# A change to a kernel

A Trainium2 kernel in raw Bass. Each change is traced through the code before it is run; then its result is given, and at the end why.

## The inputs

From the reference program:

~~~python
D_MODEL = 2048
BATCH = 1
SEQ = 256
DEPTH = 1
CHUNK = 64
PLE_DIM = 256
EPS = 1e-6
ATT_HEAD_DIM = 64
ATT_WIDTH = D_MODEL // 2
ATT_HEADS = ATT_WIDTH // ATT_HEAD_DIM
BAND_CHUNKS = 9
MAX_REL_DIST = 256
GLA_HEADS = 4
GLA_WIDTH = D_MODEL // 2
GLA_DV = GLA_WIDTH // GLA_HEADS
GLA_KEY_WIDTH = GLA_WIDTH // 2
GLA_DK = GLA_KEY_WIDTH // GLA_HEADS
GLA_GATE_RANK = 16
GLA_GATE_TAU = 16.0
MIX_WIDTH = ATT_WIDTH + GLA_WIDTH
IN_SPLITS = (ATT_WIDTH, ATT_WIDTH, ATT_WIDTH,
             GLA_KEY_WIDTH, GLA_KEY_WIDTH,
             GLA_WIDTH, GLA_WIDTH,
             GLA_GATE_RANK)
IN_PROJ_WIDTH = sum(IN_SPLITS)
D_FF = 5632
CONV_WIDTH = 3
HEAD_DIM = 64
A_Q_HEADS = 16
A_KV_HEADS = 4
A_GROUP = A_Q_HEADS // A_KV_HEADS
WINDOW = 128
B_HEADS = 16
BLOCK = 128
D_FF_2 = ((8 * D_MODEL // 3 + 255) // 256) * 256
A_Q_W = A_Q_HEADS * HEAD_DIM
A_KV_W = A_KV_HEADS * HEAD_DIM
B_W = B_HEADS * HEAD_DIM
IN_WIDTH = sum(IN_SPLITS_2)
_drawn_inputs = setup_inputs
def setup_inputs(seed=0):
    out = dict(first_inputs(seed))
    for name, value in second_inputs(seed + 1).items():
        if name != "x":
            out[name + "_2"] = value
    return out
def setup_inputs(seed=0):
    import zlib
    import numpy as np
    out = dict(_drawn_inputs(seed))
    spreads = {}
    factors = {'b_ffn_conv': 3.537,
     'norm_ple_w': 6.219,
     'norm_mix_g_2': 5.25,
     'sink_logits_2': 34.841,
     'norm_ffn_g_2': 4.071,
     'norm_final_g_2': 7.633}
    for name, (base, spread) in spreads.items():
        noise = np.random.default_rng([zlib.crc32(name.encode()), seed]).standard_normal(out[name].shape)
        drawn = base * np.exp(spread * noise) if base else spread * noise
        out[name] = __import__('jax').numpy.asarray(drawn.astype(out[name].dtype))
    for name, factor in factors.items():
        out[name] = (out[name] * factor).astype(out[name].dtype)
    return out
~~~

## The kernel

This version passes the check below. Parts that the changes do not touch are left out, as marked.

~~~python
from collections import namedtuple
from contextlib import ExitStack
import concourse.bass as bass
from concourse import mybir
F32 = mybir.dt.float32
F32R = mybir.dt.float32r
ACT = mybir.ActivationFunctionType
ALU = mybir.AluOpType
AXX = mybir.AxisListType.X
P = 128
T = 256
TB = T // P
# ... lines 13 to 16 left out
RING = 4
# ... lines 18 to 54 left out
C_UP2 = C_OUT2 + D // NT * 8
C_DOWN2 = C_UP2 + 2 * FF // NT * 8
A_IN1 = 1
A_OUT1 = A_IN1 + 6
A_UP1 = A_OUT1 + 2
A_DOWN1 = A_UP1 + 22
A_PROJ = A_DOWN1
A_PLE = A_PROJ + 2
A_IN2 = A_PLE + 2
A_BR = (A_IN2 + 9, A_IN2 + 8)
A_OUT2 = (A_BR[0] + 4, A_BR[1] + 4)
A_UP2 = (A_OUT2[0] + 2, A_OUT2[1] + 2)
A_DOWN2 = (A_UP2[0] + 11, A_UP2[1] + 11)
G_X1 = 0
G_Y1 = G_X1 + 8
G_F1 = G_Y1 + 4
G_P = G_F1 + 8
G_PLE = G_P + 1
G_X2 = G_PLE + 8
G_M2 = G_X2 + 8
G_F2 = G_M2 + 8
X_PLE, X_NORM = 0, 4
N_IN1, N_F1, N_PLE, N_END1, N_IN2, N_F2, N_END2 = range(7)
QG_COL, KG_COL, VG_COL = 0, GLA_KW, 2 * GLA_KW
QK_TILES = (4, 6, 7, 9)
V_TILES = (5, 8)
R_TILES = (10, 11)
GATE_SLOT, UP_SLOT, LOG_SLOT, DECAY_SLOT, GTURN_SLOT = 12, 15, 18, 24, 28
STATE_SLOT, ATTN_SLOT, OUT_SLOT, ROOT_SLOT = 33, 37, 41, 45
BAND_SLOTS = (51, 55, 59, 63, 70, 74, 83, 87)
SILU_SLOT = 91
W_TILE, S_TILE, IN2_TILES = 3, 9, 17
WINDOW_SLOTS = tuple(range(6, 38, 4))
STICK_TURN = 40
STICK_SLOTS = tuple(range(2, 34, 4))
TURN_IN, WEIGHTS, WEIGH = -2, 3, 4
TRIANGLE, STICK_WEIGH = 3, 4
def pair_at(starts, s):
    return starts.index(s) if s in starts else None
def banks(p):
    return 2 * (p % 2), 2 * (p % 2) + 1
def landed(n):
    return sum(2 if m < C_OUT1 and (m - C_IN1) // 8 in QK_TILES else 1 for m in range(n % RING, n + 1, RING))
def q_col(h):
    return QK_TILES[h // 4] * NT + h % 4 * HD
def k_col(h):
    return q_col(h) + NT // 2
def v_col(h):
    return V_TILES[h // 8] * NT + h % 8 * HD
Quad = namedtuple("Quad", "n half step j seven entry loads reused slots emptied rounded summed split opens ends")
def quads(stages, slots, between):
    made, loads, multiplied, rounded, summed, split = [], [0] * ENTRIES, 0, 0, 0, 0
    for first_half, orders, entry_of, at_end in stages:
        if made:
            multiplied, rounded, summed, split = [n + more for n, more in zip((multiplied, rounded, summed, split), between)]
        filled, at, behind = [0] * slots, 0, [0] * ENTRIES
        for half, order in enumerate(orders):
            sevens = [i for i, (_, seven) in enumerate(order) if seven]
            for i, (j, seven) in enumerate(order):
                places, emptied, e = [], [], entry_of(half * len(order) + i)
                if at_end and half == len(orders) - 1 and i == len(order) - 1:
                    at = slots - 4
                for size in ((3, 4) if seven else (4,)):
                    at = 0 if at + size > slots else at
                    places.append(at)
                    emptied.append(max(filled[at:at + size]))
                    for k in range(size):
                        filled[at + k] = multiplied + (k + 1 if seven else 2 * (k // 2 + 1))
                    multiplied += size
                    at += size
                loads[e] += 1
                group = sevens if seven else (0, len(order) - 1)
                made.append(Quad(len(made), first_half + half, i, j, seven, e, loads[e], behind[e], places, emptied,
                                 rounded, summed, split, i == group[0], i == group[-1]))
                behind[e] = split + 1
                rounded, split = rounded + (3 if seven else 1), split + (3 if seven else 1)
                summed += 3 if seven else 0
    return made
def multiplied_by(n):
    return sum(7 if q.seven else 4 for q in QUADS[:n + 1]) + (UP_BETWEEN[0] if n >= 2 * PER_HALF else 0)
# ... lines 135 to 141 stand in the diff
    if UP_SEVENS[it] == 1:
        return [(0, j) for j in (1, 2, 3, 4)] + [(0, 0), (1, 0)] + [(0, j) for j in (5, 6, 7)] + [(1, j) for j in range(1, 8)]
    return ([(0, j) for j in (2, 3, 4, 5)] + [(0, 0), (1, 0), (0, 6), (1, 2), (0, 1), (1, 1), (0, 7)]
            + [(1, j) for j in range(3, 8)])
def sevens_of(it):
    return [i for i in (4, 8) if i // 4 <= UP_SEVENS[it]]
def gate_whole(it):
    return (8, 9, 11)[UP_SEVENS[it]]
def sevens_ahead(it):
    return sum(UP_SEVENS[:it])
def merges_ahead(it):
    return 8 * len([n for n in UP_SEVENS[:it] if n])
def turned_bank(it):
    return 2 if any(UP_SEVENS[it + 1:it + 2]) else 0
ACT_STEPS = 5
SLOTS, ENTRIES = 11, 3
SUM_J = 9
PER_HALF = FKT // 2
EARLY, LATE = "8878787878787878787888", "8887878787878787878788"
ORDERS = [order_of(pattern, range(SUM_J), range(SUM_J, PER_HALF)) for pattern in (EARLY, LATE)]
UP_BETWEEN = (sum(UP_SEVENS), 1 + 2 * sum(UP_SEVENS), ACT_STEPS + 3 * sum(UP_SEVENS), 1 + 2 * sum(UP_SEVENS))
QUADS = quads(((0, (ORDERS[1], ORDERS[0]), lambda n: (0, 0, 1)[n] if n < 3 else (0, 2, 1)[n % 3], True),
               (2, (ORDERS[0], ORDERS[0]), lambda n: n if n < 2 else (2, 1, 0)[n % 3], False)), SLOTS, UP_BETWEEN)
QUADS1, QUADS2 = QUADS[:2 * PER_HALF], QUADS[2 * PER_HALF:]
LAST = QUADS1[-1]
UP_USED, UP_ROUNDED, UP_SUMMED, UP_SPLIT = multiplied_by(LAST.n), LAST.rounded + 1, LAST.summed, LAST.split + 1
UP_COPIED, UP_MERGED = 2, 16
SUM_ITS1, SUM_ITS2 = 5, 5
PIN_J = 13
SUM_GROUPS = (range(0, 1), range(1, 2), range(2, 5), range(5, SUM_J))
SCORES_FREE = 3 * P
SINK_FREE = SCORES_FREE + 4
NEG = -1e30
MASKED = -3e38
def pair(v, p):
    return v[p] if isinstance(v, tuple) else v
def two_blocks_kernel(nc, x, p, norm_mix_w, w_in, rel_bias, w_gate_up, b_gate, gla_norm_w, w_out, norm_ffn_w,
                      w_up, w_conv, b_conv, w_down, norm_ple_w, w_ple_gate, w_ple_proj, final_w,
                      norm_mix_g2, w_in2, sinks, w_bra, w_brb, w_out2, norm_ffn_g2, w_up2, w_down2, final_g2, out):
    ctx = ExitStack()
    with ctx:
        def sem(name):
            return ctx.enter_context(nc.semaphore(name))
        place = [nc.sbuf_base + (-nc.sbuf_base) % 64]
        def sb(name, shape, dt=F32, at=None):
            size = 4
            for n in shape[1:]:
                size *= n
            size += -size % 64
            if at is None:
                at = place[0]
                place[0] += size
            else:
                ends.append(at + size)
            return nc.alloc_sbuf_tensor_at(name, shape, dt, offset=at)
        ends = []
        vec = sb("vec", [P, 6 * KT + 4 * 2 * FKT])
        ss = sb("ss", [P, TB, 5])
        ssum = sb("ssum", [P, TB])
        nw = vec[:, 0:6 * KT].rearrange("p (n k) -> p n k", k=KT)
        cw = vec[:, 6 * KT:].rearrange("p (n k) -> p n k", k=2 * FKT)
        place[0] += -place[0] % 2048
        X = sb("X", [P, TB, D])
        stationary = place[0]
        A = sb("A", [P, KT, 2, T], F32R)
        AH, AL = A[:, :, 0, :], A[:, :, 1, :]
        WR = sb("WR", [P, RING, CHUNK_KT, NT])
        WH = sb("WH", [P, RING, CHUNK_KT, NT], F32R)
        WL = sb("WL", [P, RING, CHUNK_KT, NT], F32R)
        junk = sb("junk", [P, NT])
        ident = sb("ident", [P, P])
        neg_tri = sb("neg_tri", [P, P])
        neg_ones = sb("neg_ones", [P, P])
        neg_mask = sb("neg_mask", [P, P])
        smean = sb("smean", [P, TB])
        sroot = sb("sroot", [P, TB])
        inv = sb("inv", [P, 7, TB])
        base = place[0] + (-place[0]) % 512
        assert stationary % 2048 == 0 and base % 512 == 0
        P1 = sb("P1", [P, TB, R_TILES[0] * NT], at=base)
# ... lines 222 to 347 left out
        w_loaded = [sem(f"w_loaded{s}") for s in range(RING)]
        hi_done, lo_done, chunk_used = sem("hi_done"), sem("lo_done"), sem("chunk_used")
# ... lines 350 to 402 left out
        q_hi, q_sum, q_lo, q_used = sem("q_hi"), sem("q_sum"), sem("q_lo"), sem("q_used")
# ... lines 404 to 426 left out
        def sums_landed(q):
            n = [q.j in group for group in SUM_GROUPS].index(True)
# ... lines 429 to 443 left out
        def four(t, n):
            return t[:, n % RING:n % RING + 2].rearrange("p s k n -> p (s k) n")
# ... lines 446 to 453 left out
        def _(sp):
            def load(w, kt, cols, base, j, it=None, per=0):
                n = base + j
                first = it is None and n < RING
                at = n if it is None else n + per * it
                if not first:
                    sp.wait_ge(hi_done, at - RING + 1)
                    sp.wait_ge(lo_done, at - RING + 1)
                sp.dma_start(WR[:, n % RING], rows(w, kt, cols)).then_inc(w_loaded[n % RING], 16)
            def load_narrow(w, kt, cols, base, j, it, per):
                n = base + j
                sp.wait_ge(hi_done, n + per * it - RING + 1)
                sp.wait_ge(lo_done, n + per * it - RING + 1)
                sp.dma_start(WR[:, n % RING].rearrange("p a (b n) -> p (a b) n", n=T),
                             w[kt * P:(kt + 4) * P, cols].rearrange("(a p) n -> p a n", p=P)
                             ).then_inc(w_loaded[n % RING], 16)
            def tile(w, col, nk, base, j0, it=None, per=0, kt0=0):
                for q in range(nk // CHUNK_KT):
                    load(w, kt0 + CHUNK_KT * q, bass.ds(col, NT), base, j0 + q, it, per)
            def plain(w, base, n0, n1):
                with sp.Fori(n0, n1) as n:
                    tile(w, n * NT, KT, base, 0, n, 8)
            def load_x(n):
                cols = slice(n * T, (n + 1) * T)
                sp.dma_start(X[:, :, cols], x[:, cols].rearrange("(a p) n -> p a n", p=P)).then_inc(x_in[n], 16)
            load_x(0)
            sp.dma_start(WR[:, 0, 1], w_in[P:2 * P, QG1:QG1 + NT]).then_inc(w_loaded[0], 16)
            for n in range(1, KT // CHUNK_KT):
                load_x(n)
                load(w_in, CHUNK_KT * n, slice(QG1, QG1 + NT), C_IN1, n)
            def queries_and_keys(n, i):
                for q in range(KT // CHUNK_KT):
                    j = C_IN1 + 8 * n + q
                    sp.wait_ge(hi_done, j - RING + 1)
                    sp.wait_ge(lo_done, j - RING + 1)
                    for t, col in enumerate((QA1, KA1)):
                        cols = slice(col + i * (NT // 2), col + (i + 1) * (NT // 2))
                        sp.dma_start(WR[:, j % RING, :, t * (NT // 2):(t + 1) * (NT // 2)],
                                     rows(w_in, CHUNK_KT * q, cols)).then_inc(w_loaded[j % RING], 16)
            for n in range(1, GATE1 // NT):
                if n in QK_TILES:
                    queries_and_keys(n, QK_TILES.index(n))
                else:
                    col = (VA1 + V_TILES.index(n) * NT if n in V_TILES else
                           RG1 + R_TILES.index(n) * NT if n in R_TILES else QG1 + n * NT)
                    tile(w_in, col, KT, C_IN1 + 8 * n, 0)
            plain(w_out, C_OUT1, 0, D // NT)
            with sp.Fori(0, FF // NT) as n:
                for half in range(2):
                    for part in range(2):
                        for q in range(4):
                            load_narrow(w_up, 4 * q, bass.ds(n * NT + (part * FF + half * T), T), C_UP1,
                                        8 * half + 4 * part + q, n, 16)
            def load_sums(q):
                sp.dma_start(STA[:, q.j].rearrange("p h n -> p (h n)").bitcast(F32), sums_out[q.half // 2][q.j]
                             ).then_inc(sums_landed(q)[0], 16)
            def load_raw(w, q):
                if q.reused:
                    sp.wait_ge(q_lo, q.reused)
                sp.dma_start(raw_of(q)[:], rows(w, 2 * q.j, summed_columns(q.half, 0, 2))).then_inc(raw_in[q.entry], 16)
            sp.wait_ge(sums_stored, 16 * SUM_J)
            for q in QUADS1:
                if q.n == 2:
                    sp.wait_ge(chunk_used, C_DOWN1)
                if q.n == 4:
                    sp.wait_ge(h_lo, 1 + 2 * (FF // NT))
                load_raw(w_down, q)
                if 2 <= q.n < SUM_J + 2:
                    load_sums([s for s in QUADS1 if s.seven][q.n - 2])
                if q.half == 1 and q.step == 12:
                    sp.wait_ge(q_used, multiplied_by(PER_HALF + 8))
                    for n in range(2):
                        sp.wait_ge(hi_done, C_PROJ + n - RING + 1)
                        sp.wait_ge(lo_done, C_PROJ + n - RING + 1)
                        sp.dma_start(PWR[:, n], rows(w_ple_proj, 0, slice(n * NT, (n + 1) * NT))
                                     ).then_inc(w_loaded[n], 16)
            sp.wait_ge(q_used, multiplied_by(QUADS1[-2].n))
            for n in range(2, D // NT):
                load(w_ple_proj, 0, bass.ds(n * NT, NT), C_PROJ, n)
            plain(w_ple_gate, C_PLE, 0, D // NT)
            plain(w_in2, C_IN2, 0, 8704 // NT)
            with sp.Fori(0, D // NT) as n:
                tile(w_bra, n * NT, KT // 2, C_BR, 0, n, 8)
                tile(w_brb, n * NT, KT // 2, C_BR, 4, n, 8)
            plain(w_out2, C_OUT2, 0, D // NT)
            for it in range(FF // NT):
                for i, (a, j) in enumerate(up_order(it)):
                    load(w_up2, 2 * j, slice(a * FF + it * NT, a * FF + (it + 1) * NT), C_UP2 + 16 * it, i)
            sp.wait_ge(sums_stored, 16 * (SUM_J + SUM_ITS2))
            for q in QUADS2:
                n = q.n - QUADS2[0].n
                if n == 0:
                    sp.wait_ge(hi_done, C_DOWN2 - RING + 1)
                elif n == 1:
                    sp.wait_ge(hi_done, C_DOWN2 - 2)
                    sp.wait_ge(lo_done, C_DOWN2 - 2)
                if n == 3:
                    sp.wait_ge(hb_turned, 2 * (FF // NT))
                load_raw(w_down2, q)
                if n == 2:
                    sp.wait_ge(chunk_used, C_DOWN2)
                if 2 <= n < SUM_J + 2:
                    load_sums([s for s in QUADS2 if s.seven][n - 2])
            for ready, cols in ((scaled_act, slice(0, 2 * NT)), (scaled_dve, slice(2 * NT, D))):
                sp.wait_ge(ready, 2)
                sp.dma_start(out[0:P, cols], X[:, 0, cols]).then_inc(out_done, 16)
            for n, ready, count in ((0, scaled_act, 3), (3, scaled_dve, 3), (1, scaled_act, 4), (2, scaled_dve, 4)):
                sp.wait_ge(ready, count)
                sp.dma_start(out[P:T, n * NT:(n + 1) * NT], X[:, 1, n * NT:(n + 1) * NT]).then_inc(out_done, 16)
            sp.wait_ge(out_done, 16 * 6)
        @block.gpsimd
        def _(pool):
            pool.memset(ident[:], 0.0).then_inc(mask_step, 1)
            pool.wait_ge(mask_step, 1)
            pool.affine_select(out=ident[:], in_=ident[:], compare_op=ALU.not_equal, fill=1.0, base=0,
                               pattern=[[-1, P]], channel_multiplier=1).then_inc(masks, 1)
            pool.memset(tri_le[:], 1.0 / TAU).then_inc(mask_step, 1)
            pool.memset(tri_gt[:], 1.0 / TAU).then_inc(mask_step, 1)
            pool.memset(neg_tri[:], -1.0).then_inc(mask_step, 1)
            pool.memset(neg_mask[:], 0.0).then_inc(mask_step, 1)
            pool.wait_ge(mask_step, 5)
            pool.affine_select(out=neg_tri[:], in_=neg_tri[:], compare_op=ALU.is_ge, fill=0.0, base=0,
                               pattern=[[-1, P]], channel_multiplier=1).then_inc(masks, 1)
            pool.affine_select(out=neg_mask[:], in_=neg_mask[:], compare_op=ALU.is_ge, fill=NEG, base=-1,
                               pattern=[[1, P]], channel_multiplier=-1).then_inc(masks, 1)
            pool.affine_select(out=tri_le[:], in_=tri_le[:], compare_op=ALU.is_ge, fill=0.0, base=0,
                               pattern=[[1, P]], channel_multiplier=-1).then_inc(mask_step, 1)
            pool.affine_select(out=tri_gt[:], in_=tri_gt[:], compare_op=ALU.is_ge, fill=0.0, base=-1,
                               pattern=[[-1, P]], channel_multiplier=1).then_inc(mask_step, 1)
            pool.wait_ge(x_in[2], 16)
            for n, w in enumerate((norm_ffn_w, norm_ple_w, norm_mix_g2, norm_ffn_g2, final_w)):
                pool.dma_start(norm_rows[(n + 1) * KT:(n + 2) * KT, :], by_row(w)).then_inc(norms_in, 16)
            pool.dma_start(norm_rows[6 * KT:, :], by_row(gla_norm_w)).then_inc(norms_in, 16)
            for tap in range(3):
                pool.dma_start(conv_rows[:, tap], by_row(w_conv[tap])).then_inc(convs_in, 16)
            pool.dma_start(conv_rows[:, 3], by_row(b_conv)).then_inc(convs_in, 16)
            pool.wait_ge(mask_step, 7)
            pool.memset(tri_le[0:LOOK, LOOK:P], 0.0).then_inc(masks, 1)
            pool.memset(tri_gt[LOOK:P, 0:LOOK], 0.0).then_inc(masks, 1)
            pool.wait_ge(chunk_used, 3)
            pool.dma_start(WG[:], w_in[:, GATE1:GATE1 + RANK].rearrange("(k p) n -> p k n", p=P)).then_inc(gate_in, 16)
            for copy in range(6):
                pool.dma_start(wgu[copy * RANK:(copy + 1) * RANK, :], w_gate_up).then_inc(gla_in, 16)
            pool.dma_start(bgb[:], b_gate.partition_broadcast(P)).then_inc(gla_in, 16)
            pool.wait_ge(masks, 5)
            pool.memset(AT[:], 0.0).then_inc(at_zero, 1)
            for n in range(4):
                pool.wait_ge(chunk_used, 20 + 5 * n)
                heads = slice(4 * n, 4 * n + 4)
                pool.dma_start(BIAS[:, heads, :], bass.AP(tensor=rel_bias.tensor, offset=1 + 4 * n * (2 * MAX_REL + 1),
                                                          ap=[[1, P], [2 * MAX_REL + 1, 4], [1, 3 * P]])
                               ).then_inc(bias_in, 16)
            pool.wait_ge(at_zero, 1)
            pool.wait_ge(at_copied, 1)
            pool.affine_select(out=AT[:], in_=AT[:], compare_op=ALU.is_ge, fill=0.0, base=0,
                               pattern=[[0, TB * GLA_HEADS], [1, P]], channel_multiplier=-1).then_inc(at_masked, 1)
            pool.wait_ge(bias_in, 64)
            pool.memset(BIAS[0:LOOK, :, P:P + LOOK], MASKED).then_inc(bias_masked, 1)
            pool.wait_ge(inv_row_done, 1)
            for n in range(4 * (FF // NT)):
                pool.wait_ge(acc_free[n % 2], A_UP1 + n // 2 + 1)
                pool.tensor_tensor(U[:, n % 2], U[:, n % 2], wide(inv_row[:], [P, 2, T]), ALU.mult).then_inc(u_ready, 1)
                if n % 2 == 0 and 0 < n <= 2 * SUM_J:
                    j = n // 2 - 1
                    pool.wait_ge(sums_lo, j + 1)
                    if j:
                        pool.wait_ge(sums_stored, 16 * j)
                    pool.dma_start(sums_out[0][j], TRR[:, j % 2, 0:6 * P].bitcast(F32)).then_inc(sums_stored, 16)
            pool.wait_ge(q_used, multiplied_by([q.n for q in QUADS1 if q.j == PIN_J + 2][-1]))
            pool.dma_start(pin[:], p.rearrange("(a p) n -> p a n", p=P)).then_inc(p_fw_in, 16)
# ... lines 624 to 649 left out
        def _(pe):
            def chunk(H, L, kt, base, j, a, first, last, it=None, per=0, into=acc):
# ... lines 652 to 654 left out
                for k in range(CHUNK_KT):
# ... lines 656 to 659 left out
                    for tb in range(TB):
                        cols = slice(tb * P, (tb + 1) * P)
                        o, s = into[:, a, tb, :] if into is acc else into[:, tb, :], n % RING
# ... lines 663 to 903 left out
            def narrow_tile(j0, a, count, it=None, between=None):
                pe.wait_ge(acc_free[a], count if it is None else count + 2 * it)
                for q in range(4):
                    n = C_UP1 + j0 + q
                    pe.wait_ge(lo_done, (n if it is None else n + 16 * it) + 1)
                    high = WH[:, n % RING].rearrange("p a (b n) -> p (a b) n", n=T)
                    low = WL[:, n % RING].rearrange("p a (b n) -> p (a b) n", n=T)
# ... lines 911 to 1183 left out
            def with_sevens(it):
                order, places, turn_last = up_order(it), sevens_of(it), turn_h(it - 1, it == 1)
                pe.wait_ge(acc_free[0], A_UP2[0] + it)
                for i, (a, j) in enumerate(order):
                    if i in places:
                        s = places.index(i)
                        gate_up_seven(it, i, j, sevens_ahead(it) + s, s == 0, i == places[-1])
# ... lines 1191 to 1193 left out
            for it in range(1, FF // NT):
                if UP_SEVENS[it]:
# ... lines 1196 to 1221 left out
        def _(act):
            def hi(base, js, it=None, per=0):
                for j in js:
# ... lines 1225 to 1228 left out
                    act.wait_ge(w_loaded[n % RING], 16 * landed(n) if it is None
                                else 16 * landed(n) + 16 * (per // RING) * it)
                    if it is not None or n >= RING:
                        act.wait_ge(chunk_used, at - RING + 1)
                    act.activation(WH[:, n % RING], WR[:, n % RING], ACT.Copy).then_inc(hi_done, 1)
# ... lines 1234 to 1442 left out
            def roundings(q):
# ... lines 1444 to 1450 left out
                if q.seven:
                    for k in range(2):
                        t = q.slots[1] + 2 * k
                        act.wait_ge(q_sum, q.summed + 1 + 2 * k)
# ... lines 1455 to 1504 left out
            def ahead1(n):
                q = QUADS1[n]
                if n == 0:
                    act.wait_ge(lo_done, C_DOWN1)
                    act.wait_ge(chunk_used, C_DOWN1 - RING + 1)
# ... lines 1510 to 1649 left out
            def silu_of_gate(it):
                act.wait_ge(inv_ready, N_F2 + 1)
                if UP_SEVENS[it]:
# ... lines 1653 to 1655 left out
                for tb in range(TB):
                    gate = SG[:, tb, :] if UP_SEVENS[it] else acc[:, 0, tb, :]
                    s = act.activation(SG[:, tb, :], gate, ACT.Silu, scale=inv[:, N_F2, tb:tb + 1])
                s.then_inc(acc_free[0], 1)
            def hi_pair(n):
                for m in (n, n + 1):
                    act.wait_ge(w_loaded[m % RING], 16 * landed(m))
                act.wait_ge(chunk_used, n + 2 - RING)
                act.activation(four(WH, n)[:, 1:], four(WR, n)[:, 1:], ACT.Copy).then_inc(hi_done, 2)
            def hi_sums(k):
                for m in range(2):
                    act.wait_ge(q_sum, UP_SUMMED + ACT_STEPS + 3 * k + 1 + 2 * m)
                    act.activation(USH[:, 2 * m:2 * m + 2], USF[:, 2 * m:2 * m + 2], ACT.Copy).then_inc(q_hi, 1)
            def copy_up_p1(it):
                act.wait_ge(q_used, UP_USED + sevens_ahead(it + 1))
# ... lines 1671 to 1682 left out
            def up2(it, split, sums=0):
                base, places = C_UP2 + 16 * it, sevens_of(it)
                if UP_SEVENS[it] == 0:
# ... lines 1686 to 1688 left out
                    if it == 0:
                        act.wait_ge(q_sum, UP_SUMMED + ACT_STEPS)
                        act.activation(ASH[:], ASF[:], ACT.Copy).then_inc(q_hi, 1)
                    split(range(14, 16))
                elif UP_SEVENS[it] == 1:
# ... lines 1694 to 1698 left out
                else:
                    hi_pair(base + 8)
                    hi_sums(sevens_ahead(it) + 1)
# ... lines 1702 to 1706 left out
                if UP_SEVENS[it + 1]:
                    hi_pair(base + 20)
                    turned_h(it, sums)
                    hi_sums(sevens_ahead(it + 1))
# ... lines 1711 to 1754 left out
        def _(dve):
            def lo(base, js, it=None, per=0):
                for j in js:
# ... lines 1758 to 1762 left out
                    dve.tensor_tensor(WL[:, n % RING], WR[:, n % RING], WH[:, n % RING].bitcast(F32),
# ... lines 1764 to 2030 left out
            def remainders(q):
# ... lines 2032 to 2041 left out
                dve.tensor_tensor(sums[:, 0:2], raw[:, 1:3], wide(raw[:, 0:1], [P, 2, NT]), ALU.add).then_inc(q_sum, 1)
                dve.wait_ge(q_sum, q.summed + 1)
                dve.tensor_tensor(sums[:, 2], sums[:, 0], raw[:, 2], ALU.add).then_inc(q_sum, 1)
                dve.wait_ge(q_sum, q.summed + 2)
                dve.tensor_tensor(sums[:, 3], sums[:, 2], raw[:, 3], ALU.add).then_inc(q_sum, 1)
# ... lines 2047 to 2301 left out
            def gated_h(it):
                dve.wait_ge(chunk_used, C_UP2 + 16 + 16 * it)
                dve.wait_ge(acc_free[0], A_UP2[0] + it + 1)
                if UP_SEVENS[it]:
                    for tb in range(TB):
                        dve.tensor_tensor(HB[:, tb, :], acc[:, 1, tb, :], HB[:, tb, :], ALU.add).then_inc(merged, 1)
                for tb in range(TB):
                    if UP_SEVENS[it]:
                        dve.wait_ge(merged, UP_MERGED + merges_ahead(it) + 7 + tb)
                    up = HB[:, tb, :] if UP_SEVENS[it] else acc[:, 1, tb, :]
# ... lines 2312 to 2315 left out
                n, (p1, g) = merges_ahead(it), [HB[:, tb, :] for tb in range(TB)]
                q5, p7, p6 = [tp[:, k, :] for k in range(1, 4)]
                s0, s1 = [SG[:, tb, :] for tb in range(TB)]
                dve.wait_ge(p1_copied, UP_COPIED + n // 8 + 1)
                dve.tensor_tensor(g, p6, p1, ALU.add).then_inc(merged, 1)
                dve.wait_ge(chunk_used, C_UP2 + 16 * it + gate_whole(it))
                dve.wait_ge(acc_free[1], A_UP2[1] + it)
                dve.wait_ge(merged, UP_MERGED + n + 1)
                dve.tensor_tensor(s0, acc[:, 0, 0, :], g, ALU.subtract).then_inc(merged, 1)
                dve.wait_ge(merged, UP_MERGED + n + 2)
                dve.tensor_tensor(g, p7, g, ALU.add).then_inc(merged, 1)
                dve.tensor_tensor(s0, q5, s0, ALU.add).then_inc(merged, 1)
                dve.wait_ge(merged, UP_MERGED + n + 3)
                dve.tensor_tensor(s1, acc[:, 0, 1, :], g, ALU.subtract).then_inc(merged, 1)
                dve.wait_ge(merged, UP_MERGED + n + 5)
                dve.tensor_tensor(s1, q5, s1, ALU.add).then_inc(merged, 1)
            def sums_of_activations():
                dve.wait_ge(turned_lo, G_F2 + 2)
                whole = ASF[:].rearrange("p j (k t) -> p (j k) t", t=T)
                dve.tensor_tensor(whole, AH[:, 0:4, :].bitcast(F32), AL[:, 0:4, :].bitcast(F32), ALU.add).then_inc(q_sum, 1)
                a11, a21, a12, a22 = [ASF[:, :, k * P:(k + 1) * P] for k in range(4)]
                dve.wait_ge(q_sum, UP_SUMMED + 1)
                dve.tensor_tensor(a22, a21, a22, ALU.subtract).then_inc(q_sum, 1)
                dve.wait_ge(q_sum, UP_SUMMED + 2)
                dve.tensor_tensor(a21, a11, a21, ALU.subtract).then_inc(q_sum, 1)
                dve.wait_ge(q_sum, UP_SUMMED + 3)
                dve.tensor_tensor(a11, a22, a11, ALU.subtract).then_inc(q_sum, 1)
                dve.wait_ge(q_sum, UP_SUMMED + 4)
                dve.tensor_tensor(a12, a12, a11, ALU.add).then_inc(q_sum, 1)
            def sums_of_blocks(n, k):
                r = four(WR, n)
                for m in (n, n + 1):
                    dve.wait_ge(w_loaded[m % RING], 16 * landed(m))
                if k:
                    dve.wait_ge(q_used, UP_USED + k)
                at = ACT_STEPS + 3 * k
                dve.tensor_tensor(USF[:, 0:2], r[:, 1:3], wide(r[:, 0:1], [P, 2, NT]), ALU.add).then_inc(q_sum, 1)
                dve.wait_ge(q_sum, UP_SUMMED + at + 1)
                dve.tensor_tensor(USF[:, 2], USF[:, 0], r[:, 2], ALU.add).then_inc(q_sum, 1)
                dve.wait_ge(q_sum, UP_SUMMED + at + 2)
                dve.tensor_tensor(USF[:, 3], USF[:, 2], r[:, 3], ALU.add).then_inc(q_sum, 1)
            def lo_pair(n):
                dve.wait_ge(hi_done, n + 2)
                dve.tensor_tensor(four(WL, n)[:, 1:], four(WR, n)[:, 1:], four(WH, n)[:, 1:].bitcast(F32),
                                  ALU.subtract).then_inc(lo_done, 2)
            def lo_sums(k):
                for m in range(2):
                    dve.wait_ge(q_hi, UP_ROUNDED + 2 * k + m + 2)
                    dve.tensor_tensor(USL[:, 2 * m:2 * m + 2], USF[:, 2 * m:2 * m + 2],
                                      USH[:, 2 * m:2 * m + 2].bitcast(F32), ALU.subtract).then_inc(q_lo, 1)
            def turned_h(it):
                for b in range(2):
                    dve.wait_ge(hb_hi, 2 * it + b + 1)
                    cols = slice(it * 4 + 2 * b, it * 4 + 2 * b + 2)
                    dve.tensor_tensor(BL[:, cols, :].rearrange("p a t -> p (a t)"), tp[:, turned_bank(it) + b, :],
                                      BH[:, cols, :].bitcast(F32).rearrange("p a t -> p (a t)"),
                                      ALU.subtract).then_inc(hb_lo, 1)
            def make_sums(it, n):
                a11, a21, a12, a22 = [SR[:, 0:n, k * P:(k + 1) * P] for k in range(3, 7)]
                n = 4 * (SUM_J + it)
                dve.tensor_tensor(a22, a21, a22, ALU.subtract).then_inc(sums_made, 1)
                dve.wait_ge(sums_made, n + 1)
                dve.tensor_tensor(a21, a11, a21, ALU.subtract).then_inc(sums_made, 1)
                dve.wait_ge(sums_made, n + 2)
                dve.tensor_tensor(a11, a22, a11, ALU.subtract).then_inc(sums_made, 1)
                dve.wait_ge(sums_made, n + 3)
                dve.tensor_tensor(a12, a12, a11, ALU.add).then_inc(sums_made, 1)
            def up2(it, split, sums=0):
                base = C_UP2 + 16 * it
                if UP_SEVENS[it] == 0:
                    split(range(8, 12))
                    if it == 0:
                        sums_of_activations()
                    split(range(12, 16))
                    if it == 0:
                        dve.wait_ge(q_hi, UP_ROUNDED + 1)
                        dve.tensor_tensor(ASL[:], ASF[:], ASH[:].bitcast(F32), ALU.subtract).then_inc(q_lo, 1)
                elif UP_SEVENS[it] == 1:
                    split(range(8, 13))
                    gate_sums(it)
# ... lines 2396 to 2403 stand in the diff
                    split(range(14, 16))
                split(range(16, 20))
                gated_h(it)
                if UP_SEVENS[it + 1]:
                    k = sevens_ahead(it + 1)
                    sums_of_blocks(base + 20, k)
                    lo_pair(base + 20)
                    turned_h(it)
                    lo_sums(k)
# ... lines 2413 to 2421 stand in the diff
                    dve.tensor_tensor(BL[:, s1, P:T], SR[:, 0:sums, 6 * P:], BH[:, s1, P:T].bitcast(F32), ALU.subtract)
                    dve.tensor_tensor(SRR[:, 0:sums, 3 * P:6 * P], SR[:, 0:sums, 3 * P:6 * P], high.bitcast(F32),
                                      ALU.subtract).then_inc(sums_lo, 1)
            for it in range(FF // NT - 1):
                up2(it, lambda js: lo(C_UP2 + 16 * it, js), max(0, min(2, SUM_J - 2 * it)))
            def weight(n):
                dve.wait_ge(sk_fg_in, 32)
                dve.wait_ge(squared, 8 * N_END2 + 2 * (n + 1))
                xs = X[:, :, n * NT:(n + 1) * NT]
                dve.tensor_tensor(xs, xs, wide(fw2[:, None, n * NT:(n + 1) * NT], [P, TB, NT]),
                                  ALU.mult).then_inc(weighted, 1)
            it = FF // NT - 1
            lo(C_UP2 + 16 * it, range(8, 16))
            remainders(QUADS2[0])
            gated_h(it)
            remainders(QUADS2[1])
            turned_h(it)
            for q in QUADS2[2:]:
                remainders(q)
                behind(q)
                if q.half == 3 and q.step in (11, 13):
                    weight((q.step - 11) // 2)
            sums_of_half, _ = summands(3)
            def add_last(tb, n):
                dve.wait_ge(rows_done, 2 * tb + n + 1)
                xs = x_slice(3, tb, n)
                dve.tensor_tensor(xs, sums_of_half[tb][n], xs, ALU.add).then_inc(last_added, 1)
            dve.wait_ge(merged, merged_ahead(3) + 8)
            add_last(0, 0)
            add_last(0, 1)
            add_last(1, 0)
            for tb in range(TB):
                if tb:
                    add_last(1, 1)
                    dve.wait_ge(last_added, 4)
                    xs = X[:, tb, D - T:]
                    dve.scalar_tensor_tensor(merge2[:, 0:T], xs, 1.0, xs, ALU.mult, ALU.mult,
                                             accum_out=ss[:, tb, 4:5]).then_inc(late_square, 1)
                    dve.wait_ge(late_square, 1)
                dve.wait_ge(squared, 8 * N_END2 + 6 + 2 * tb)
                dve.tensor_reduce(ssum[:, tb:tb + 1], ss[:, tb, :], AXX, ALU.add).then_inc(sums, 1)
                dve.wait_ge(sums, N_END2 + 1 + tb)
                dve.tensor_scalar(smean[:, tb:tb + 1], ssum[:, tb:tb + 1], 1.0 / D, EPS, ALU.mult,
                                  ALU.add).then_inc(mean, 1)
                dve.wait_ge(root, N_END2 + 1 + tb)
                dve.reciprocal(inv[:, N_END2, tb:tb + 1], sroot[:, tb:tb + 1]).then_inc(inv_ready, 1)
                dve.wait_ge(inv_ready, N_END2 + 1 + tb)
                xs = X[:, tb, 3 * NT:]
                dve.scalar_tensor_tensor(xs, xs, inv[:, N_END2, tb:tb + 1], fw2[:, 3 * NT:], ALU.mult,
                                         ALU.mult).then_inc(scaled_dve, 1)
                xs = X[:, tb, 2 * NT:3 * NT]
                dve.scalar_tensor_tensor(xs, xs, inv[:, N_END2, tb:tb + 1], fw2[:, 2 * NT:3 * NT], ALU.mult,
                                         ALU.mult).then_inc(scaled_dve, 1)
_NAMES = ['x', 'p', 'norm_mix_w', 'w_in', 'att_rel_bias', 'w_gla_gate_up', 'b_gla_gate', 'gla_norm_w', 'w_out',
          'norm_ffn_w', 'w_ffn_up', 'w_ffn_conv', 'b_ffn_conv', 'w_ffn_down', 'norm_ple_w', 'w_ple_gate',
          'w_ple_proj', 'final_norm_w', 'norm_mix_g_2', 'w_in_2', 'sink_logits_2', 'w_branch_a_2', 'w_branch_b_2',
          'w_out_2', 'norm_ffn_g_2', 'w_ffn_in_2', 'w_ffn_down_2', 'norm_final_g_2']
def kernel(**inputs):
    import numpy as _np
    import concourse.bacc as _bacc
    from concourse import mybir as _mybir
    from concourse.bass_utils import run_bass_kernel_spmd as _run
    nc = _bacc.Bacc("TRN2", target_bir_lowering=False, num_devices=1)
    arrays, args = {}, []
    for name in _NAMES:
        a = _np.ascontiguousarray(inputs[name])
        while a.ndim > 1 and a.shape[0] == 1:
            a = a[0]
        arrays[f"in_{name}_dram"] = a
        args.append(nc.dram_tensor(f"in_{name}_dram", a.shape, _mybir.dt.from_np(a.dtype), kind="ExternalInput").ap())
    args.append(nc.dram_tensor("out_0_dram", (T, D), F32, kind="ExternalOutput").ap())
    two_blocks_kernel(nc, *args)
    r = _run(nc, [arrays], core_ids=[0])
    return r.results[0]["out_0_dram"].reshape(1, T, D)
~~~

## The check

Each version is built for the chip and then run in the instruction-level simulator with its race detector on. The run must end, and the outputs must be finite and agree with the reference within bounds. A version can fail by a data race, a semaphore race, a deadlock, NaN or inf, wrong values, a read of memory that it has not written, or a refusal by the build. The simulator fills memory that was never written with NaN and refuses most reads of bytes that still belong to an earlier tile.

## Change 1, to the kernel above

~~~diff
--- before.py
+++ after.py
@@ -135,7 +135,7 @@
 def order_of(pattern, sevens, eights):
     sevens, eights = iter(sevens), iter(eights)
     return [(next(sevens), True) if c == "7" else (next(eights), False) for c in pattern]
-UP_SEVENS = (0, 1, 1, 1, 1, 2, 2, 2, 2, 0, 0)
+UP_SEVENS = (0, 2, 2, 2, 2, 2, 2, 2, 2, 0, 0)
 def up_order(it):
     if UP_SEVENS[it] == 0:
         return [(a, j) for a in range(2) for j in range(8)]
@@ -2396,8 +2396,8 @@
                     split(range(13, 16))
                 else:
                     k = sevens_ahead(it) + 1
+                    lo_pair(base + 8)
                     sums_of_blocks(base + 8, k)
-                    lo_pair(base + 8)
                     lo_sums(k)
                     split(range(10, 14))
                     gate_sums(it)
@@ -2413,9 +2413,10 @@
                 else:
                     split(range(20, 22))
                     turned_h(it)
+                split([22])
                 if sums:
                     make_sums(it, sums)
-                split(range(22, 24))
+                split([23])
                 if sums:
                     s1, high = slice(it * 4, it * 4 + 2 * sums, 2), SRR[:, 0:sums, 0:3 * P]
                     dve.wait_ge(sums_hi, SUM_J + it + 1)
~~~

### Trace

1. The diff, hunk by hunk.
 - `UP_SEVENS` goes from `(0,1,1,1,1,2,2,2,2,0,0)` to `(0,2,2,2,2,2,2,2,2,0,0)`. It touches the chunk order of `w_up2`, the counts `UP_BETWEEN` and `sevens_ahead`, and semaphores `q_used`, `q_sum`, `q_hi`, `q_lo`.
 - In DVE `up2`, in the two-sevens branch, `lo_pair(base + 8)` moves ahead of `sums_of_blocks(base + 8, k)`. It touches WR, WH, WL, USF, `lo_done`, `q_sum`.
 - In DVE `up2`, `split([22])` moves ahead of `make_sums`, and `split([23])` stays after it. It touches WR/WL, `lo_done`, SR, `sums_made`.

2. Counts of hunk 1. FF // NT = 5632/512 = 11 trips, and the tuple has 11 entries. The sum goes from 12 to 16, so `UP_BETWEEN` becomes (16, 33, 5+48 = 53, 33), derived from the same tuple. `sevens_ahead` becomes 0, 0, 2, 4, 6, 8, ..., 16. Is any k skipped? For it=1 the first seven is k=0, prepared at the end of it=0 by `sums_of_blocks(base + 20, 0)`, and the second is k = 0+1 = 1. For it=2 the first is k=2, and the last trip it=8 has k = 14 and 15. All 16 are produced once. `merges_ahead` tests only for non-zero and is unchanged.

3. Order for value 2. `up_order` gives indices 4, 5 = (0,0),(1,0) and 8, 9 = (0,1),(1,1); sevens are at 4 and 8. The last gate chunk, (0,7), is index 10, so `gate_whole` = 11 agrees. `sums_of_activations` covers `AH[:, 0:4]`, hence j=0 and j=1, so the second seven has its activation sums. This closes.

4. Hunk 2, the wait side. `lo_pair(n)` waits `hi_done >= n + 2`. ACT runs `hi_pair(base + 8)` before `hi_sums(sevens_ahead(it) + 1)`, and `hi_pair` waits only on `w_loaded` and `chunk_used`. It does not need the sums, so the new order makes no cycle there. WL is free too: `hi_pair` waited `chunk_used >= n + 2 - RING` before adding to `hi_done`.

5. Hunk 2, the buffer side: who holds WR until the sums have read it? `sums_of_blocks` reads `r = four(WR, n)`, slots n%4 and n%4+1, in three instructions: `r[:, 1:3]` with `r[:, 0:1]`, then `r[:, 2]`, then `r[:, 3]`. The SP refill is `load`, here with it=None and `at = n`:
 `sp.wait_ge(hi_done, at - RING + 1)` and `sp.wait_ge(lo_done, at - RING + 1)`, then the DMA into `WR[:, n % RING]`.
 Neither wait names `q_sum`.

6. Trip it=1, base B = C_UP2+16. Chunk B+12 reuses the slot of B+8 and needs `hi_done >= B+9`, `lo_done >= B+9`. Chunk B+13 reuses the slot of B+9 and needs B+10 in both. ACT's `hi_pair` brings `hi_done` to B+10; DVE's `lo_pair` ends with `.then_inc(lo_done, 2)`, giving B+10. Both refills are then released. DVE has still to run all three additions over those slots.
 In the old order the additions stood ahead of `lo_pair`. The third waits for `q_sum` from the first two, and the `lo_done` increment came from a later instruction of the in-order Vector queue, behind the last WR read.

7. Could another wait hold SP? The loop over `up_order(it)` calls only `load`; chunks B+10 and B+11 need at most `lo_done >= B+8`, already met. The `w_loaded` waits inside `sums_of_blocks` are `>=` and pass before or after a refill. The additions also wait `q_used >= UP_USED + 1`, a wait on PE that can leave them standing while the DMA lands. Nothing orders the DMA write to WR against the DVE reads. The same holds on it=2..8. For `base + 20` the order sums, then `lo_pair`, is intact.

8. Hunk 3. `split([22])` waits on ACT's rounding of chunk base+22. Could ACT need `sums_made` before that rounding, making a cycle with `make_sums`? ACT's lines after `hi_sums(sevens_ahead(it + 1))` are left out, so this stays undecided. On DVE, every chunk 20 to 23 is still split once and in order, and the refill count of `lo_done` stays consecutive. `make_sums` keeps its own `sums_made` chain.

9. Other places of hunk 1: `gate_sums` for it=1..4 now follows `split(range(10, 14))`. Chunk 13's rounding needs `chunk_used >= B+10`, below the B+11 that `gate_sums` wants, so no circularity appears in the printed lines. PE's `gate_up_seven` body is left out.

10. Weighing. The unseen ACT order could hide a deadlock, but no printed line shows one. The WR race follows wholly from printed lines: `lo_done` releases the slots while `sums_of_blocks` has yet to read them. It is unordered on every schedule, first at it=1, where the DMA of chunk B+12 overwrites the slot of B+8. Wrong sums could follow, but the race detector should meet the unordered access first. The forecast is a data race.

Verdict before the run: it fails with a data race (chance of passing: 4 in 100).

### Result

The version failed with a data race.

~~~text
RaceCondition: Single-core race (core 0)
WRITE(WR_54) without proper synchronization with prior op READ(WR_54) which is DVE instruction #1693, but this WRITE is only synchronized with DVE instructions through #1692. The current op is SDMA packets on HWDGE queue of SP (qSPDynamicHW) engines 0,1,2,3,4,5,6,7,8,9,10,11,12,13,14,15 (#661 on engine 0).
Prior Instruction I-19917 : DVE TensorTensor wait:S[q_used]>=231 out=[dt.float32@USF_135_set:[[2048, 128], [1, 1024]]] in=[dt.float32@WR_54_set+512:[[4096, 128], [1, 1024]], dt.float32@WR_54_set:[[4096, 128], [0, 2], [1, 512]]] op=AluOpType.add  update:S[q_sum]++1
Current Instruction I-1238 :  SP DMACopy wait:S[lo_done]>=565 out=[dt.float32@WR_54_set:[[4096, 128], [512, 2], [1, 512]]] in=[dt.float32@in_w_ffn_in_2_dram_set+11540480:[[11264, 128], [1441792, 2], [1, 512]]] queue=qSPDynamicHW mode=Copy oob_is_err=True cce_op=AluOpType.bypass single_packet=False ant_dge_precooked=True  update:S[w_loaded0]+=16
~~~

## Trying a fix

Steps 5 and 6 found it: I-19917, waiting `q_used` >= 231, is the first addition of `sums_of_blocks`; I-1238, waiting `lo_done` >= 565, refills its slot 0 with chunk B+12. The subtraction of `lo_pair` must follow the three reads again; one order cures it=1 to 8.

~~~diff
--- before.py
+++ after.py
@@ -2397,6 +2397,6 @@
                 else:
                     k = sevens_ahead(it) + 1
+                    sums_of_blocks(base + 8, k)
                     lo_pair(base + 8)
-                    sums_of_blocks(base + 8, k)
                     lo_sums(k)
                     split(range(10, 14))
~~~

The increment that frees both slots again comes behind the additions, whose `q_sum` waits order the reads before it; no count moves. The sixteen sevens and the early `split([22])` stay. The remaining risk is in left-out lines: ACT may want `sums_made` before it rounds chunk 22, or trips 1 to 4 may clash over turn banks or SR now that two sevens meet `make_sums`. A pass is somewhat likelier than not. Chance of passing: 66 in 100.

The patched version passed the check.

The pass confirms that the race came from `lo_pair` standing ahead of the additions. The patch cures it by taking back that one move, and `UP_SEVENS` and the early `split([22])` stay, neither tested alone; the patched version was not run on a chip. The forecast's "whose `q_sum` waits order the reads before it" holds for the first two additions; the third read has only its place ahead of `lo_pair` in the Vector queue.

## Why change 1 failed

The rule is in the code: `load` refills a WR slot after waiting on `hi_done` and `lo_done` alone. The rounding of `hi_pair` does not wait for the additions, so here the `lo_done` increment must follow every Vector read of that slot. Before the change the additions stood ahead of `lo_pair` in the Vector queue, so `lo_done` covered them too.

A chip would be exposed as well: an addition can sit waiting for PE while the DMA overwrites its operand. The Trainium skill's overview calls unsynchronised access to the same memory a real hazard.

The trace in hindsight. The forecast was right, and by the right cause. Steps 5 to 7 decided it, and they hold. Step 8 rested on left-out ACT lines about `make_sums`, and step 9 on the unseen `gate_up_seven`. The patched version keeps both the new `UP_SEVENS` and the moved `split([22])` and passes, which settles both doubts for the simulator. No second fault showed.

To carry over. When a split or copy that frees a ring slot is moved ahead of another read of the same slot, check which semaphores the refill waits on and whether each read still comes before an increment that one of those waits needs.
